# A change to a kernel

A Trainium2 kernel in raw Bass. Each change is traced through the code before it is run; then its result is given, and at the end why.

## The inputs

From the reference program:

~~~python
D_MODEL = 2048
BATCH = 1
SEQ = 512
DEPTH = 1
DEC_BATCH = 8
DEC_SEQ = 1
PAST_LEN = 1024
PAGE_SIZE = 128
HEAD_DIM = 64
N_HEADS = (D_MODEL // 2) // HEAD_DIM
N_KV = N_HEADS // 4
Q_PER_KV = N_HEADS // N_KV
ATTN_W = N_HEADS * HEAD_DIM
KV_W = 2 * N_KV * HEAD_DIM
CMP_BLOCK = 32
CMP_STRIDE = 16
CMP_R = CMP_BLOCK // CMP_STRIDE
CMP_HIDDEN = 2 * HEAD_DIM
SEL_BLOCK = 64
SEL_TOPN = 16
WINDOW = 512
SEL_Q_BLOCK = 64
WIN_Q_BLOCK = 128
SELECT_FORCE = 1.0e4
ATTN_SCALE = HEAD_DIM ** -0.5
D_INNER = D_MODEL // 2
SSM_HEAD_DIM = 64
N_SSM_HEADS = D_INNER // SSM_HEAD_DIM
N_SSM_GROUPS = 2
SSM_HEADS_PER_GROUP = N_SSM_HEADS // N_SSM_GROUPS
D_STATE = 128
CONV_W = 4
CONV_DIM = D_INNER + 2 * N_SSM_GROUPS * D_STATE
SSD_CHUNK = 256
MIX_W = ATTN_W + D_INNER
D_FF = 4 * D_MODEL
IN_SPLITS = (ATTN_W, KV_W, KV_W, KV_W, 3 * N_HEADS, D_INNER, CONV_DIM, N_SSM_HEADS)
IN_COLS = sum(IN_SPLITS)
NORM_EPS = 1e-5
kernel_name = 'nsa_ssd_parallel_hybrid_step'
~~~

The reference program's inputs, by name, type and shape:

~~~text
x_prompt: float32 [1, 512, 2048]
x_sample: float32 [8, 1, 2048]
cache_kv_cmp: float32 [1, 80, 128, 2, 4, 64]
cache_kv_sel: float32 [1, 80, 128, 2, 4, 64]
state_kv_win: float32 [1, 8, 512, 2, 4, 64]
state_conv: float32 [1, 8, 3, 1536]
state_ssm: float32 [1, 8, 16, 64, 128]
page_table: int32 [8, 8]
ln_mix: float32 [1, 2048]
w_in: float32 [1, 2048, 5184]
cmp_pe: float32 [1, 2, 32, 64]
cmp_w1: float32 [1, 2, 32, 64, 128]
cmp_b1: float32 [1, 2, 128]
cmp_w2: float32 [1, 2, 128, 64]
cmp_b2: float32 [1, 2, 64]
conv_w: float32 [1, 4, 1536]
conv_b: float32 [1, 1536]
dt_bias: float32 [1, 16]
a_log: float32 [1, 16]
d_skip: float32 [1, 16]
ssm_norm: float32 [1, 1024]
w_out: float32 [1, 2048, 2048]
ln_mlp: float32 [1, 2048]
w_up: float32 [1, 2048, 8192]
w_down: float32 [1, 8192, 2048]
ln_final: float32 [2048]
~~~

## The kernel

This version passes the check below. Parts that the changes do not touch are left out, as marked.

~~~python
from contextlib import ExitStack
import concourse.bass as bass
from concourse import mybir
F32 = mybir.dt.float32
F32R = mybir.dt.float32r
I32 = mybir.dt.int32
U32 = mybir.dt.uint32
ALU = mybir.AluOpType
ACT = mybir.ActivationFunctionType
AX = mybir.AxisListType
P = 128
D_MODEL = 2048
# ... lines 13 to 16 left out
KT = D_MODEL // P
# ... lines 18 to 35 left out
MIX = 2048
# ... lines 37 to 44 left out
PK, PN = 4, 256
N_RAW, N_SPLIT = 4, 2
# ... lines 47 to 49 left out
GD_PIECES = KT // PK
OUT_BLOCKS = D_MODEL // PN
OUT_PIECES = OUT_BLOCKS * (MIX // P // PK)
N_X = D_MODEL // PN
# ... lines 54 to 60 stand in the diff
J_X, J_GD, J_Z = 10, 16, 17
G_IN = NTILE + 1
MLP0 = OUT0 + OUT_PIECES
R_LNMIX, R_LNMLP, R_LNFIN, R_SSMN, R_CB, R_CW, R_B1, R_B2K = 0, 16, 32, 48, 56, 68, 116, 118
# ... lines 65 to 73 left out
class Part:
    def __init__(self, sem, base):
        self.sem, self.base = sem, base
    def __call__(self, n):
        return self.sem, n + self.base
def build_program(nc, i, o):
    with ExitStack() as ctx:
        def sem(name):
            return ctx.enter_context(nc.semaphore(name))
        def series(name, *parts):
            shared, base_ = sem(name), 0
            for _, count in parts:
                yield Part(shared, base_)
                base_ += count
# ... lines 88 to 96 left out
        n_dm, n_fac, n_sf, n_o, n_mix, u_lo_rdy = series("n_dve_end", ("n_dm", 1), ("n_fac", 1), ("n_sf", 1), ("n_o", 2), ("n_mix", 8), ("u_lo_rdy", 32))
# ... lines 98 to 103 left out
        f_g, f_mix, h_T, u_relu = series("f_dve_done", ("f_g", 8), ("f_mix", 8), ("h_T", 32), ("u_relu", 64))
        c_prod, r_turned, as_s, n_sc, h_bc, b_done = series("pe_done_1", ("c_prod", 16), ("r_turned", 18), ("as_s", 128), ("n_sc", 8), ("h_bc", 16), ("b_done", 400))
        c_turned, as_T, h_masked, q_used = series("pe_done_2", ("c_turned", 64), ("as_T", 96), ("h_masked", 16), ("q_used", 512))
# ... lines 107 to 112 left out
        base = nc.sbuf_base - 53200 * 4
        limit = 53200 * 4
        def at(name, shape, off, dt=F32):
            n = 4
            for s in shape[1:]:
                n *= s
            assert off + n <= limit, (name, off + n, limit)
            return nc.alloc_sbuf_tensor_at(name, shape, dt, offset=base + off)
        TILE = NT * 4
        M_CONST, M_RING = 0, 12288
        M_RAW, M_HI, M_LO = M_RING, M_RING + 16384, M_RING + 24576
        M0 = M_RING + 32768
        A0, A1, A2, A3, A4 = (M0 + n * KT * TILE for n in range(5))
# ... lines 126 to 139 left out
        h_hi = at("h_hi", [P, KT, NT], A0, F32R)
        h_lo = at("h_lo", [P, KT, NT], A1, F32R)
# ... lines 142 to 145 left out
        seg_raw = at("seg_raw", [P, STRIDE, 8, HD], A0)
        seg_ord = at("seg_ord", [P, 8, STRIDE, HD], A0 + 32768)
# ... lines 148 to 157 left out
        block = ctx.enter_context(nc.Block())
# ... lines 159 to 187 left out
        def rows(src, lo, n):
            SMALL_LOADS.append((prow[lo:lo + n, :], src))
# ... lines 190 to 197 left out
        for half in range(2):
            SMALL_LOADS.append((prow[R_B2K:R_B2K + 1, half * HD:half * HD + HD], i["cmp_b2"][0, 0:1, :]))
        SMALL_LOADS.append((w2[:], i["cmp_w2"].rearrange("a c f d -> f (a c) d")))
        SMALL_LOADS.append((b2v_bc[:], i["cmp_b2"][0, 1, :].partition_broadcast(P)))
        SMALL_LOADS.append((hpar[DT0:DT0 + NH, 0:1], i["dt_bias"].rearrange("a h -> h a")))
        SMALL_LOADS.append((hpar[DT0:DT0 + NH, 1:2], i["a_log"].rearrange("a h -> h a")))
        for half in range(2):
            SMALL_LOADS.append((dskip[half * HD:half * HD + HD, :],
                                i["d_skip"].rearrange("a (k h) -> (a h) k", h=2)[half].partition_broadcast(HD)))
        N_SMALL = len(SMALL_LOADS)
        def const_sp(e):
            pg = i["page_table"]
            e.dma_start(ptab_c[:], bass.AP(pg.tensor, 0, [[1, 16], [16, 4]]),
                        allow_slow_non_contiguous=True).then_inc(tab_ld, 16)
            e.dma_start(ptab_s[:], bass.AP(pg.tensor, 0, [[1, NB], [NB, NB]]),
# ... lines 213 to 220 left out
        def const_pool(e, ch):
            def keep(tile, op, fill, base_, cm, pattern):
                ch.settle()
                ch.step(e.affine_select(out=tile, in_=tile, compare_op=op, fill=fill, base=base_,
                                        pattern=pattern, channel_multiplier=cm))
            e.memset(prow[:], 0.0).then_inc(pool_c, 1)
            ch.step(e.iota(pidx[:, 0:1], pattern=[[0, 1]], base=0, channel_multiplier=1))
            ch.step(e.memset(sel_pg[:], 1.0))
            for x, w in enumerate((8, 16)):
# ... lines 230 to 237 left out
        def const2_pool(e, ch):
            def keep(tile, op, fill, base_, cm, pattern):
                ch.settle()
                ch.step(e.affine_select(out=tile, in_=tile, compare_op=op, fill=fill, base=base_,
# ... lines 242 to 245 left out
            ch.step(e.iota(blk_i[:], pattern=[[1, 17]], base=1, channel_multiplier=0))
# ... lines 247 to 263 left out
        def const_dve(e, ch):
# ... lines 265 to 274 left out
            e.scalar_tensor_tensor(out=idx_c[:], in0=PS[:, 2, 0:4], scalar=8.0,
                                   in1=p_mod[:, 0:1].to_broadcast([P, 4]), op0=ALU.mult, op1=ALU.add).then_inc(idx_rdy, 1)
            e.scalar_tensor_tensor(out=idx_s[:], in0=PS[:, 2, 4:12], scalar=16.0,
                                   in1=p_mod[:, 1:2].to_broadcast([P, NB]), op0=ALU.mult, op1=ALU.add).then_inc(idx_rdy, 1)
# ... lines 279 to 309 left out
        assert MF + 11648 + 4096 <= limit
        hid = at("hid", [P, 2, 8, 64], M_HI + 4096)
        hid_s = at("hid_s", [P, 2, 8, 64], M_HI)
        def compress_pool(e):
            rows_c = i["cache_kv_cmp"].rearrange("a n (s j) c g d -> (a n s) (j c g d)", j=STRIDE)
            for t in range(N_ST):
# ... lines 316 to 319 left out
                e.indirect_dma_start(
                    out=seg_raw[:].rearrange("p j c d -> p (j c d)"), out_offset=None, in_=rows_c,
                    in_offset=bass.IndirectOffsetOnAxis(ap=idx_c[:, t:t + 1], axis=0)).then_inc(seg_ld, 16)
        def compress_pe(e):
            def turn(u, half):
                t, c = divmod(u, 2)
                for g in (2 * half, 2 * half + 1):
# ... lines 327 to 337 left out
            def products(u, r):
                c = u % 2
                for j in range(8):
                    hi, lo = seg_hi[c][:, :, j, :], seg_lo[c][:, :, j, :]
                    wh, wl = w1_hi[:, c, r, j, :], w1_lo[:, c, r, j, :]
                    for n, (w, x) in enumerate(((wh, hi), (wh, lo), (wl, hi))):
# ... lines 344 to 395 left out
        def seg_low(e, u):
            for g in range(NKV):
                for h in range(2):
                    f = (u * NKV + g) * 2 + h
                    e.wait_ge(*c_ev_act(f + 1))
                    e.tensor_tensor(seg_lo[u % 2][:, g, 4 * h:4 * h + 4, :],
                                    PS[:, f % 4, :].rearrange("p (j s) -> p j s", j=4),
                                    seg_hi[u % 2][:, g, 4 * h:4 * h + 4, :].bitcast(F32),
                                    ALU.subtract).then_inc(c_ev_dve.sem, 1)
# ... lines 405 to 425 left out
        def compress_dve(e, ch):
            def outputs(t):
# ... lines 428 to 434 left out
                e.tensor_tensor(vc[0:NCMP_S, 2 * t:2 * t + 2, :].rearrange("p b (g d) -> p (b g) d", d=HD),
                                PS[0:NCMP_S, 6, :].rearrange("p (x d) -> p x d", d=HD),
                                b2v_bc[0:NCMP_S, :].unsqueeze(1).to_broadcast([NCMP_S, 8, HD]),
                                ALU.add).then_inc(c_vout, 1)
            e.wait_ge(pe_par, 3)
            for c in range(2):
                for r in range(2):
                    e.wait_ge(w1_split[0], 2 * c + r + 1)
                    e.tensor_tensor(w1_lo[:, c, r], w1[:, c, r], w1_hi[:, c, r].bitcast(F32),
                                    ALU.subtract).then_inc(w1_split[1], 1)
# ... lines 445 to 477 left out
        def x_act(e, ch):
            e.wait_ge(pool_c, 4)
            for k in range(KT):
# ... lines 481 to 484 left out
                if k in (11, 13):
                    hi_piece(e, k // 13, k // 13, 1, first=True, paired=True)
# ... lines 487 to 500 left out
        def x_dve(e, ch):
            for k in range(KT):
                e.wait_ge(*x_hi(k + 1))
                s = 2 * (k % 3)
                e.scalar_tensor_tensor(out=h_lo[:, k, :], in0=psf[:, s * 512:s * 512 + NT],
                                       scalar=pcol[:, R_LNMIX + k:R_LNMIX + k + 1],
                                       in1=h_hi[:, k, :].bitcast(F32), op0=ALU.mult,
                                       op1=ALU.subtract).then_inc(x_lo.sem, 1)
# ... lines 509 to 538 left out
        def load_piece(e, n, n0, parts, first=False):
# ... lines 540 to 542 left out
            for dst, src in parts:
                e.dma_start(dst, src).then_inc(w_land[n0 % N_RAW], 16)
# ... lines 545 to 551 left out
        def hi_piece(e, n, n0, uses, first=False, paired=False):
            e.wait_ge(w_land[n0 % N_RAW], 32 * uses)
# ... lines 554 to 558 left out
        def lo_piece(e, n, n0, paired=False):
# ... lines 560 to 563 left out
        def mul_piece(e, n, n0, bank, hi, lo, k0, first, last, tiles=2):
# ... lines 565 to 631 left out
        def proj_out(e, tile, bank, count=1):
            e.tensor_tensor(proj[:, tile], PS[:, bank:bank + 2, 0:HN], rstd_bc[:], ALU.mult).then_inc(g_out, count)
# ... lines 634 to 675 left out
        def proj_pe(e):
            def block(n, n0, bank):
                for kp in range(4):
                    e.wait_ge(*x_lo(PK * (kp + 1)))
                    mul_piece(e, n + kp, n0 + kp, bank, h_hi, h_lo, kp * PK, kp == 0, kp == 3)
# ... lines 681 to 690 left out
            with e.Fori(1, J_GD // 2) as it:
                for half in range(2):
                    e.wait_ge(g_out, it * 4 + (2 * half - 2))
# ... lines 694 to 698 left out
            with e.Fori(0, 2) as it:
                for half in range(2):
                    e.wait_ge(g_out, it * 4 + (2 * half + 2 * J_Z - 2))
# ... lines 702 to 727 left out
        def rows_copy(e, par, copy, done):
            for f, (dst, n, _) in enumerate(R_FILLS):
                if f % 2 == par:
                    e.wait_ge(*r_turned(f + 1))
                    copy(dst, PS[0:n, f % 8, :]).then_inc(done, 1)
# ... lines 733 to 768 left out
        def segments(e, same, copy, done):
            for a in range(2):
# ... lines 771 to 773 left out
                copy(dst[:, a], src[:, x]).then_inc(done, 1)
# ... lines 775 to 903 left out
        def stack_dve(e, first, end):
            for n in range(first, end):
                kind, x, y = STACKED[n]
                if kind == "q":
                    for a in range(2):
# ... lines 909 to 911 left out
                        e.scalar_tensor_tensor(out=q_st[other, h, :], in0=pt[rows_, T_Q + 4 * x + y, 0:SEQ],
                                               scalar=HD ** -0.5, in1=q_st[rows_, h, :].bitcast(F32), op0=ALU.mult,
                                               op1=ALU.subtract).then_inc(as_lo, 1)
                else:
# ... lines 916 to 919 left out
                    for to in (rows_, other):
                        e.tensor_tensor(k_ll[x][y][to, :], src, hh[rows_, :].bitcast(F32),
                                        ALU.subtract).then_inc(as_lo, 1)
# ... lines 923 to 993 left out
        def pc_normed(e, ch, g):
# ... lines 995 to 1006 left out
            e.tensor_tensor(p[:], p[:], fc.unsqueeze(2).to_broadcast([P, 16, 32]), ALU.mult).then_inc(ac_p, 1)
        def att_cmp_dve(e, ch):
            def shifted(g):
# ... lines 1010 to 1017 left out
                e.tensor_tensor(p[:], p[:], mx.unsqueeze(2).to_broadcast([P, 16, 32]), ALU.subtract).then_inc(ac_sub, 1)
# ... lines 1019 to 1234 left out
        def smp_pool(e, ch):
            e.wait_ge(n_gate, 16)
            rows_s = i["cache_kv_sel"].rearrange("a n (s j) c g d -> (a n s) (j c g d)", j=8)
            def gather(b, slot):
                e.indirect_dma_start(
                    out=SEL[slot].rearrange("p j c -> p (j c)"), out_offset=None, in_=rows_s,
                    in_offset=bass.IndirectOffsetOnAxis(ap=idx_s[:, b:b + 1], axis=0)).then_inc(n_ld[slot], 16)
# ... lines 1242 to 1246 left out
            for b in range(4, NB):
                e.wait_ge(n_v, SLOT.index(SLOT[b], 4 if b == 7 else 0) + 1)
# ... lines 1249 to 1367 left out
        def key_copy(e, b, x, copy, done):
# ... lines 1369 to 1371 left out
            copy(kT[:, gp, c0:c0 + 512], PS[:, 4 + f % 3, :]).then_inc(done, 1)
# ... lines 1373 to 1425 left out
        def smp_dve(e, ch):
# ... lines 1427 to 1467 left out
            e.tensor_tensor(drop_b[:], dropadd[:, 0:16].unsqueeze(1).to_broadcast([P, NB, 16]),
                            own_batch[:].unsqueeze(2).to_broadcast([P, NB, 16]), ALU.mult).then_inc(n_drop.sem, 1)
# ... lines 1470 to 1519 left out
        def part_factors(e, ch):
# ... lines 1521 to 1533 left out
            e.tensor_tensor(two(e_s[:, 64:96]), two(neg_m[:]), both(neg_new[:]), ALU.subtract).then_inc(n_dm.sem, 1)
# ... lines 1535 to 1559 left out
            e.tensor_tensor(sel_f[QR].rearrange("p (k a) h -> p k a h", a=2),
                            PS[QR, 0, 256:264].rearrange("p (k a) -> p k a", a=2).unsqueeze(3).to_broadcast([96, 4, 2, NH]),
                            sel_4[QR].unsqueeze(1).to_broadcast([96, 4, 2, NH]), ALU.mult).then_inc(n_sf.sem, 1)
        NC = SEQ // P
        R = slice(DT0, DT0 + NH)
# ... lines 1565 to 1629 left out
        def ssd_sp(e):
# ... lines 1631 to 1646 left out
            for x, uses in enumerate(ST_USES):
                e.wait_ge(e_st[x], 16 * uses)
# ... lines 1649 to 1655 left out
        def ssd_pool(e, ch):
            e.wait_ge(n_v, 7)
            for x, count in enumerate((3, 2, 2, 1)):
                e.wait_ge(n_ld[x], 16 * count)
# ... lines 1660 to 1667 left out
            e.affine_select(out=sel_p[R].rearrange("p k (a n) -> p k a n", a=2),
                            in_=sel_p[R].rearrange("p k (a n) -> p k a n", a=2), compare_op=ALU.is_equal,
                            fill=0.0, base=0, pattern=[[-2, 8], [-1, 2], [0, HD]],
# ... lines 1671 to 1691 left out
        def dt_one_plus(e, ch):
# ... lines 1693 to 1698 left out
            ch.step(e.tensor_tensor(na, ex, na, ALU.subtract))
# ... lines 1700 to 1703 left out
        def dt_softplus(e, ch):
            x, na, ex, _, l = (sp[n][R, :] for n in range(5))
# ... lines 1706 to 1724 left out
        def dt_last_sums(e, ch):
# ... lines 1726 to 1731 left out
            e.tensor_tensor(acs_r[R_LO, :], acs[R, :], acs_r[R, :].bitcast(F32), ALU.subtract).then_inc(d_al.sem, 1)
# ... lines 1733 to 1748 left out
        def dt_columns(e, ch):
# ... lines 1750 to 1756 left out
            e.tensor_tensor(aet[:], PS[:, 7, 256:320].rearrange("p (c h) -> p c h", h=NH), dta[:, :, 1, :],
                            ALU.subtract).then_inc(d_ae.sem, 1)
# ... lines 1759 to 1761 left out
        def xs_scaled(e, ch, half):
            x = xdt_s[half]
            e.wait_ge(*d_xsT(half + 1))
# ... lines 1765 to 1767 left out
            e.tensor_tensor(xs_t[R_MID].rearrange("p (h d) -> p h d", d=HD),
                            PS[0:NB, 7, :].rearrange("p (h d) -> p h d", d=HD),
                            dta_s[:, 8 * half:8 * half + 8].unsqueeze(2).to_broadcast([NB, 8, HD]),
                            ALU.mult).then_inc(d_xdt.sem, 1)
            e.wait_ge(*d_xdt(half + 1))
# ... lines 1773 to 1775 left out
            ch.step(e.tensor_tensor(x[R_MID], xs_t[R_MID], x[R_TOP].bitcast(F32), ALU.subtract))
        def rows_low(e, ch):
# ... lines 1778 to 1787 left out
            e.tensor_tensor(bct[R_END], bct[R_END].bitcast(F32), bct[R_TOP].bitcast(F32),
                            ALU.subtract).then_inc(e_low.sem, 1)
        def x_scaled(e, f):
            c, half = f // 2, f % 2
            e.wait_ge(*d_xT(f + 1))
            e.tensor_tensor(xdt_c(c)[:, 4 * half:4 * half + 4], by_pair(PS[:, 4 if f == 7 else 7, :]),
                            per_head(dta[:, c, 0, 8 * half:8 * half + 8]).to_broadcast([P, 4, 2, HD]),
                            ALU.mult).then_inc(d_xdt.sem, 1)
        def cb_masked(e):
            for g in range(NG):
                e.wait_ge(*d_cb(g + 1))
                e.tensor_tensor(cbm[:, g], PS[:, 6 + g, :].rearrange("p (c l) -> p c l", l=P),
                                causT[:].unsqueeze(1).to_broadcast([P, NC, P]), ALU.mult).then_inc(d_cbm.sem, 1)
        def to_end(e, c):
# ... lines 1802 to 1805 left out
            elif c >= 2:
                e.wait_ge(*d_st(2 * (c - 1)))
            e.tensor_tensor(by_pair(xdte[:, c % 2]), xdt_c(c), per_head(te[:, c, :]).to_broadcast([P, 8, 2, HD]),
                            ALU.mult).then_inc(d_xdte, 1)
        def ssd_dve(e, ch):
            for c in range(NC):
                if c:
                    e.wait_ge(d_stc, 2 * c)
                    ch.step(e.tensor_tensor(st[:, c].rearrange("p (h d) -> p h d", d=HD),
                                            st[:, c - 1].rearrange("p (h d) -> p h d", d=HD),
                                            dcb[:, c, :].unsqueeze(2).to_broadcast([P, NH, HD]), ALU.mult))
# ... lines 1817 to 1907 left out
        def xs_turn(e, half):
            e.wait_ge(*d_xa(4 * half + 4))
            if half == 0:
# ... lines 1911 to 1914 left out
            for x in range(4):
                last = e.transpose(PS[0:NB, 7, x * P:x * P + P], xa[:, 4 * half + x, SEQ:NT], ident[:])
            last.then_inc(d_xsT.sem, 1)
        def x_chunk_turn(e, f):
            c, half = f // 2, f % 2
            if f == 0:
                e.wait_ge(*d_btok(2))
            elif f < 7:
# ... lines 1923 to 1926 left out
            for x in range(4):
                last = e.transpose(PS[:, 4 if f == 7 else 7, x * P:x * P + P],
                                   xa[:, 4 * half + x, c * P:c * P + P], ident[:])
# ... lines 1930 to 1952 left out
        def ssd_pe(e):
# ... lines 1954 to 1958 left out
            def mask(h):
                e.wait_ge(*h_ebc(h + 1))
                e.matmul(PS[:, SPREAD_BANK[h % 3], :], upper_r[:],
                         ident_r[:].unsqueeze(1).to_broadcast([P, NC, P]), start=False, stop=True,
# ... lines 1963 to 1988 left out
            for k in range(NH // 2):
# ... lines 1990 to 2003 left out
                for c in range(NC):
                    cols = slice(c * P, c * P + P)
                    for x, h in enumerate(heads):
                        last = e.matmul(PS[x * HD:x * HD + HD, 4 + k % 2, cols], xdt[:, h // 2, c * P + x * HD:c * P + x * HD + HD],
                                        dec[:, h % HS, cols], start=True, stop=(c == 0))
                    if c:
                        for x, h in enumerate(heads):
# ... lines 2011 to 2045 left out
        def step_read(e, b):
# ... lines 2047 to 2050 left out
            e.tensor_tensor(grouped(tmp_s[:]), grouped(s[:]), c_row.unsqueeze(2).to_broadcast([P, NG, 4, DS]),
# ... lines 2052 to 2082 left out
        sqb = [at(f"sqb{x}", [P, 2, NT], off) for x, off in enumerate((M_RING + 16384, MF + 8192))]
        X_ACT, X_DVE = (0, 1, 2, 3, 7, 9, 11, 13, 15, KT), (4, 5, 6, 8, 10, 12, 14)
        def taken(k):
            if k in X_ACT:
                return x_act_in, X_ACT.index(k) + 1
            return x_dve_in, X_DVE.index(k) + 1
        def ssd_end_act(e, ch):
# ... lines 2090 to 2103 left out
            for n, x in enumerate(X_ACT[4:]):
# ... lines 2105 to 2126 left out
        x_r = [at(f"x_r{t}", [P, D_MODEL], off) for t, off in enumerate((A2, A2 + 8192, M_RING + 24576, MF))]
# ... lines 2128 to 2130 left out
        mix_hi = at("mix_hi", [P, KT, NT], A1, F32R)
        mix_lo = at("mix_lo", [P, KT, NT], A2, F32R)
        ssq_a = at("ssq_a", [P, NT], 4096)
        sq2 = at("sq2", [P, 2, NT], 4096 + TILE)
        y_out = at("y_out", [P, 4, D_MODEL], A1)
        ys_out = at("ys_out", [NB, D_MODEL], A2)
        ssq_f = at("ssq_f", [P, NT], A0)
# ... lines 2138 to 2158 stand in the diff
        x_act_in, x_dve_in = sem("x_act_in"), sem("x_dve_in")
        r_pe, m_hi, m_lo, o_hi, o_lo, o_sq, o_sum, o_pe, o_rms, o_rstd = (
            sem(n) for n in ("r_pe", "m_hi", "m_lo", "o_hi", "o_lo", "o_sq", "o_sum", "o_pe", "o_rms",
                             "o_rstd"))
        q_land = [Part(w_land[s], 32 * (MLP0 // N_RAW)) for s in range(N_Q)]
        q_step, q_sum = sem("q_step"), sem("q_sum")
        u_kept = sem("u_kept")
# ... lines 2166 to 2169 left out
        def x_again(e, t):
# ... lines 2171 to 2173 left out
            elif t == 3:
# ... lines 2175 to 2179 left out
        OUT_DONE = {OUT_ORDER.index((blk, 3)) + 2: blk for blk in range(OUT_BLOCKS)}
        def out_sp(e):
            e.wait_ge(*f_T(2))
            for x, (blk, kp) in enumerate(OUT_ORDER):
# ... lines 2184 to 2190 left out
        def out_pe(e):
            e.wait_ge(*taken(KT))
            e.wait_ge(*taken(X_DVE[-1]))
            for x, (blk, kp) in enumerate(OUT_ORDER):
# ... lines 2195 to 2199 left out
                elif (blk, kp) == (1, 0):
# ... lines 2201 to 2211 left out
        def out_act(e):
# ... lines 2213 to 2218 left out
            for x, uses in enumerate(ST_USES):
                e.wait_ge(e_st[x], 16 * uses)
# ... lines 2221 to 2229 left out
            for n in range(5, OUT_PIECES + 1):
                if n < OUT_PIECES:
# ... lines 2232 to 2236 left out
                elif n - 1 in OUT_DONE and OUT_DONE[n - 1] < 4:
                    pair_hi(e, OUT_DONE[n - 1])
            e.wait_ge(w_lo_rdy, OUT0 + 30)
            quad_hi(e, 0, 0)
            quad_hi(e, 1, 1)
# ... lines 2242 to 2246 left out
            quad_hi(e, 2, 2)
            pair_raw(e, 6)
            pair_hi(e, 5)
            quad_hi(e, 3, 3)
            pair_raw(e, 7)
            pair_hi(e, 6)
            quad_hi(e, 4, 0)
# ... lines 2254 to 2275 left out
        def mix_low(e, k):
            e.wait_ge(m_hi, k + 1)
            e.tensor_tensor(mix_lo[:, k, :], mixf[:, k, :], mix_hi[:, k, :].bitcast(F32), ALU.subtract).then_inc(m_lo, 1)
# ... lines 2279 to 2292 left out
        def pair_sums(e, j):
            r, b12 = x_raw7[j], x_b12[j % 2]
            e.wait_ge(*h_raw(j + 1))
            e.tensor_tensor(r[:, 6, :], b12[:], r[:, 2, :], ALU.subtract).then_inc(h_T.sem, 1)
            e.tensor_tensor(r[:, 5, :], b12[:], r[:, 0, :], ALU.subtract).then_inc(h_T.sem, 1)
            e.wait_ge(*h_T(4 * j + 1))
            e.tensor_tensor(r[:, 4, :], r[:, 6, :], r[:, 0, :], ALU.subtract).then_inc(h_T.sem, 1)
# ... lines 2300 to 2304 left out
        def pair_lo(e, j):
            e.wait_ge(o_hi, j + 1)
            e.tensor_tensor(x_lo7[j][:], x_raw7[j][:], x_hi7[j][:].bitcast(F32), ALU.subtract).then_inc(o_lo, 1)
        def out_dve(e, ch):
# ... lines 2309 to 2321 left out
            for k in range(8, 12):
                mix_low(e, k)
            lo_piece(e, OUT0 + 4, 4)
            for k in range(12, KT):
# ... lines 2326 to 2331 stand in the diff
                        residual(e, 2 * blk + m, 4 * (blk % 2) + 2 * m)
                if n - 1 in OUT_DONE and OUT_DONE[n - 1] < 4:
                    pair_sums(e, OUT_DONE[n - 1])
                if n - 2 in OUT_DONE and OUT_DONE[n - 2] < 4:
                    pair_lo(e, OUT_DONE[n - 2])
            e.wait_ge(w_used, MLP0 - 1)
            quad_lo(e, 0, 0)
            quad_lo(e, 1, 1)
# ... lines 2340 to 2342 left out
            pair_sums(e, 4)
            pair_sums(e, 5)
            pair_lo(e, 4)
            quad_lo(e, 2, 2)
# ... lines 2347 to 2352 stand in the diff
            pair_lo(e, 7)
        def residual(e, tile, bank):
            e.tensor_tensor(x_acc[:, tile], PS[:, bank:bank + 2, 0:HN], x_acc[:, tile], ALU.add).then_inc(g_out, 1)
# ... lines 2356 to 2363 stand in the diff
                else:
                    e.wait_ge(o_sum, k)
                    e.tensor_tensor(ssq_a[:], ssq_a[:], sq2[:, k % 2, :], ALU.add).then_inc(o_sum, 1)
        def load_quad(e, s, w, row, col):
# ... lines 2368 to 2384 stand in the diff
        def quad_lo(e, n, s):
            e.wait_ge(*q_hi(n + 1))
            e.tensor_tensor(q_lo7[s][:], q_raw[s][:, 0:7, :], q_hi7[s][:].bitcast(F32), ALU.subtract).then_inc(q_lo.sem, 1)
        def mul_quad(e, n, s, x, first, last, free=()):
            e.wait_ge(*q_lo(n + 1))
            for bank, (wi, xi) in enumerate(PRODUCTS):
                for at_bank, sem_, value in free:
                    if at_bank == bank:
                        e.wait_ge(sem_, value)
                wh, wl, hi, lo = q_hi7[s][:, wi, :], q_lo7[s][:, wi, :], x_hi7[x][:, xi, :], x_lo7[x][:, xi, :]
                for c, (w, v) in enumerate(((wh, hi), (wh, lo), (wl, hi))):
                    mm = e.matmul(PS[:, bank, 0:HN], w, v, start=first and c == 0, stop=last and c == 2)
                if last and bank < 5:
                    mm.then_inc(b_done.sem, 1)
            mm.then_inc(q_used.sem, 1)
# ... lines 2400 to 2404 left out
        def down_free(b):
            if isinstance(b, int) and b == 0:
                return up_free(N_U)
            r = 5 * N_U + 7 * b - 7
            return ((0, *b_read(r + 2)), (1, *b_read(r + 3)), (2, *b_read(r + 4)), (3, *b_read(r + 5)),
                    (4, *b_read(r + 6)), (5, *b_read(r + 7)))
        def mlp_pe(e):
            for j in range(N_X):
                e.wait_ge(o_lo, j + 1)
                mul_quad(e, j, j % N_Q, j, j == 0, j == N_X - 1, up_free(0) if j == 0 else ())
                if j in (3, 5):
                    rms_pe(e, j // 5)
# ... lines 2417 to 2452 stand in the diff
            e.dma_start(x_raw7[q % 8][:].rearrange("p k n -> p (k n)"), u_rows[q]).then_inc(u_ld[q % 4].sem, 16)
        def u_high(e, q):
            e.wait_ge(*u_ld[q % 4](16 * (q // 4 + 1)))
            e.activation(x_hi7[q % 8][:], x_raw7[q % 8][:], ACT.Copy).then_inc(u_hi_rdy.sem, 1)
        def u_low(e, q):
# ... lines 2458 to 2464 stand in the diff
                        stage[:, 0:7, :].rearrange("p k n -> p (k n)")).then_inc(u_kept, 16)
        def mlp_sp(e):
            def up(p, z, first=False):
                if not first:
                    e.wait_ge(*q_lo(p * N_X + (z - N_Q + 1)))
                load_quad(e, z % N_Q, w_u, z * PN, p * PN)
            for z in range(2, N_X):
# ... lines 2472 to 2503 stand in the diff
            e.wait_ge(*b_done(p * 5 + 1))
            e.activation(stage[:, 0, :], PS[:, 0, 0:HN], ACT.Copy).then_inc(b_first.sem, 1)
        def up_read(e, p):
            r = lambda n: p * 5 + n
            if not (isinstance(p, int) and p == 0):
                e.wait_ge(u_kept, p * 16)
            e.wait_ge(*b_first(p + 1))
            e.wait_ge(*b_done(r(3)))
            e.tensor_tensor(stage[:, 7, :], stage[:, 0, :], PS[:, 2, 0:HN], ALU.subtract).then_inc(b_read.sem, 1)
            e.wait_ge(*b_read(r(1)))
            e.tensor_tensor(stage[:, 2, :], stage[:, 7, :], PS[:, 1, 0:HN], ALU.add).then_inc(b_read.sem, 1)
            e.wait_ge(*b_read(r(2)))
            e.wait_ge(*b_done(r(4)))
            e.tensor_tensor(stage[:, 1, :], stage[:, 2, :], PS[:, 3, 0:HN], ALU.add).then_inc(b_read.sem, 1)
            e.wait_ge(*b_done(r(5)))
            e.wait_ge(*b_read(r(3)))
            e.tensor_tensor(stage[:, 2:8:5, :], stage[:, 2:8:5, :],
                            PS[:, 4, 0:HN].unsqueeze(1).to_broadcast([P, 2, HN]), ALU.add).then_inc(b_read.sem, 1)
            e.wait_ge(*q_used(p * N_X + N_X))
            e.wait_ge(*b_read(r(4)))
            e.tensor_tensor(stage[:, 0:8:7, :], stage[:, 0:8:7, :], PS[:, 5:7, 0:HN], ALU.add).then_inc(b_read.sem, 1)
        def up_relu(e, p):
            e.wait_ge(*b_read(p * 5 + 5))
            for h, rows_ in enumerate((slice(0, 2), slice(2, 8, 5))):
                e.scalar_tensor_tensor(out=stage[:, rows_, :], in0=stage[:, rows_, :], scalar=0.0,
                                       in1=rstd_bc[:, h].unsqueeze(1).to_broadcast([P, 2, HN]), op0=ALU.max,
                                       op1=ALU.mult).then_inc(u_relu.sem, 1)
        def up_square(e, p):
            e.wait_ge(*u_relu(p * 2 + 2))
            e.activation(stage[:, 0:3, :], stage[:, 0:3, :], ACT.Square).then_inc(u_sq.sem, 1)
            e.activation(stage[:, 7, :], stage[:, 7, :], ACT.Square).then_inc(u_sq.sem, 1)
        def up_sums(e, p):
            e.wait_ge(*u_sq(p * 2 + 2))
            e.tensor_tensor(stage[:, 6, :], stage[:, 7, :], stage[:, 2, :], ALU.subtract).then_inc(u_T.sem, 1)
            e.wait_ge(*u_T(p * 3 + 1))
            e.tensor_tensor(stage[:, 4:6, :], stage[:, 6:8, :],
                            stage[:, 0, :].unsqueeze(1).to_broadcast([P, 2, HN]), ALU.subtract).then_inc(u_T.sem, 1)
            e.wait_ge(*u_T(p * 3 + 2))
# ... lines 2542 to 2576 stand in the diff
            e.wait_ge(*b_done(d + 1))
            if first:
                e.tensor_copy(s[:], PS[:, 0, 0:HN]).then_inc(b_read.sem, 1)
            else:
                e.tensor_tensor(s[:], s[:], PS[:, 0, 0:HN], ALU.add).then_inc(b_read.sem, 1)
            e.tensor_tensor(x[:, 0], x[:, 0], PS[:, 0, 0:HN], ALU.add).then_inc(b_read.sem, 1)
            e.wait_ge(*b_done(d + 2))
            e.tensor_tensor(x[:, 2:4], x[:, 2:4], twice(1), ALU.add).then_inc(b_read.sem, 1)
            e.wait_ge(*b_done(d + 3))
            e.wait_ge(*b_read(r + 1))
            e.tensor_tensor(s[:], s[:], PS[:, 2, 0:HN], ALU.subtract).then_inc(b_read.sem, 1)
            e.wait_ge(*b_done(d + 4))
            e.wait_ge(*b_read(r + 3))
            e.tensor_tensor(x[:, 2], x[:, 2], PS[:, 3, 0:HN], ALU.add).then_inc(b_read.sem, 1)
            e.wait_ge(*b_done(d + 5))
            e.tensor_tensor(x[:, 1:4:2], x[:, 1:4:2], twice(4), ALU.add).then_inc(b_read.sem, 1)
            e.wait_ge(*q_used(n0 + size))
            e.wait_ge(*b_read(r + 6))
            e.tensor_tensor(x[:, 0:2], x[:, 0:2], PS[:, 5:7, 0:HN], ALU.add).then_inc(b_read.sem, 1)
            if last:
                e.wait_ge(*b_read(r + 7))
                e.tensor_tensor(x[:, 1:4], x[:, 1:4], s[:].unsqueeze(1).to_broadcast([P, 3, HN]),
# ... lines 2599 to 2636 stand in the diff
        def final_act(e, blk):
            for k in (2 * blk, 2 * blk + 1):
                e.wait_ge(g_out, G_LAST + k + 1)
                e.wait_ge(o_sum, KT + k - 1)
                e.activation(sq_f[:, k % 2, :], xf[:, k, :], ACT.Square).then_inc(o_sq, 1)
                e.activation(xf[:, k, :], xf[:, k, :], ACT.Copy,
                             scale=pcol[:, R_LNFIN + k:R_LNFIN + k + 1]).then_inc(y_0rdy, 1)
        def final_pool(e, m):
            for k in (2 * m, 2 * m + 1):
                e.wait_ge(o_sq, KT + k + 1)
                if k == 0:
                    e.tensor_copy(ssq_f[:], sq_f[:, 0, :]).then_inc(o_sum, 1)
                else:
                    e.wait_ge(o_sum, KT + k)
                    e.tensor_tensor(ssq_f[:], ssq_f[:], sq_f[:, k % 2, :], ALU.add).then_inc(o_sum, 1)
# ... lines 2652 to 2655 left out
        def y_done(t, q):
            f = max(Y_FILLS.index((t, x)) for x in range(q + 1))
# ... lines 2658 to 2660 left out
        def final_pe(e):
# ... lines 2662 to 2670 left out
            e.wait_ge(*b_read(5 * N_U + 7 * len(BLOCKS) - 2))
# ... lines 2672 to 2683 left out
        def final_out(e, par, copy, done):
            for f, (t, q) in enumerate(Y_FILLS):
                if f % 2 == par:
# ... lines 2687 to 2689 left out
                    copy(dst, PS[0:n, f % 6, :], y_rstd[0:n, t:t + 1]).then_inc(done, 1)
# ... lines 2691 to 2720 left out
        @block.sync
        def _(e):
# ... lines 2723 to 2734 left out
        @block.gpsimd
        def _(e):
# ... lines 2737 to 2746 left out
        @block.scalar
        def _(e):
# ... lines 2749 to 2767 left out
        @block.vector
        def _(e):
# ... lines 2770 to 2786 left out
        @block.tensor
        def _(e):
# ... lines 2789 to 2829 left out
~~~

## The check

Each version is built for the chip and then run in the instruction-level simulator with its race detector on. The run must end, and the outputs must be finite and agree with the reference within bounds. A version can fail by a data race, a semaphore race, a deadlock, NaN or inf, wrong values, a read of memory that it has not written, or a refusal by the build. The simulator fills memory that was never written with NaN and refuses most reads of bytes that still belong to an earlier tile.

## Change 1, to the kernel above

~~~diff
--- before.py
+++ after.py
@@ -54,7 +54,8 @@
 N_U = DFF // PN
 Q_UP = N_U * N_X
 Q_ALL = 2 * Q_UP
-CHUNKS = ((0, 4), (4, 4), (8, 6), (14, 6), (20, 6), (26, 6))
+FIRST_ENDS = (2, 2, 3, 4, 5, 6, 7, 8)
+LATE_ENDS = {28: 28, 29: 28, 30: 28}
 PRODUCTS = ((0, 0), (6, 6), (4, 4), (2, 3), (5, 5), (1, 1), (3, 2))
 OUT0 = IN_PIECES + GD_PIECES
 C_X = C_Z + DI
@@ -2138,21 +2139,29 @@
         sq_f = at("sq_f", [P, 2, NT], A0 + TILE)
         XB = HN * 4
         OPS = 14592
-        X_AT = (A0, A0 + OPS, A4, A4 + OPS, A1, A1 + OPS, A1 + 2 * OPS, A1 + 3 * OPS)
+        X_AT = (A0, A0 + OPS, A4 + 4096, A4 + 4096 + OPS, A1, A1 + OPS, A1 + 2 * OPS, A1 + 3 * OPS)
         x_hi7 = [at(f"x_hi7_{s}", [P, 7, HN], off, F32R) for s, off in enumerate(X_AT)]
         x_lo7 = [at(f"x_lo7_{s}", [P, 7, HN], off + OPS // 2, F32R) for s, off in enumerate(X_AT)]
         x_raw7 = [at(f"x_raw7_{s}", [P, 7, HN], off + OPS // 2) for s, off in enumerate(X_AT)]
         x_b12 = [at(f"x_b12_{s}", [P, HN], off) for s, off in enumerate((10336, A4 + 2 * OPS + 4096))]
         N_Q = 4
-        q_raw = [at(f"q_raw{s}", [P, 8, P], off)
-                 for s, off in enumerate((A0 + 2 * OPS, A4 + 2 * OPS, A1 + 4 * OPS, A1 + 4 * OPS + 4096))]
         assert A1 + 4 * OPS + 8192 <= A3 and A4 + 2 * OPS + 4096 + XB <= limit
         q_hi7 = [at(f"q_hi7_{s}", [P, 7, P], M_RING + 128 + 3584 * s, F32R) for s in range(N_Q)]
         q_lo7 = [at(f"q_lo7_{s}", [P, 7, P], M_HI + off, F32R) for s, off in enumerate((0, 8192, 4096, 12288))]
         stage = at("stage", [P, 8, HN], 4096)
+        q_far = at("q_far", [P, (A4 - A0 - 2 * OPS) // 4 + 1024], A0 + 2 * OPS)
+        q_near = at("q_near", [P, 2, 8, P], A1 + 4 * OPS)
+        eight = lambda ap: ap.rearrange("p (a n) -> p a n", a=8)
+        q_raw = [eight(q_far[:, 0:1024]), eight(q_far[:, (A4 - A0 - 2 * OPS) // 4:(A4 - A0 - 2 * OPS) // 4 + 1024]),
+                 q_near[:, 0], q_near[:, 1]]
+        def q_two(half, first, count, step=1):
+            part = list(q_far[:].ap[0]) if half == 0 else list(q_near[:].ap[0])
+            t, apart = (q_far, (A4 - A0 - 2 * OPS) // 4) if half == 0 else (q_near, 1024)
+            pat = [part, [apart, 2], [step * P, count], [1, P]]
+            return bass.AP(t[:].tensor, first * P, pat)
         s_acc = [at(f"s_acc{m}", [P, HN], off)
-                 for m, off in enumerate((1536, 1536 + 1056, M_RING + 14464, A4 + 2 * OPS + 4096,
-                                          4096, 5152, 6208, 7264))]
+                 for m, off in enumerate((7264, 1536, 1536 + 1056, M_RING + 14464, A4 + 2 * OPS + 4096,
+                                          4096, 5152, 6208))]
         x_quad = x_acc[:].rearrange("p (m a) h n -> p m (a h) n", a=2)
         u_rows = nc.dram_tensor("u_rows", (N_U, P, 7 * HN), F32, kind="Internal").ap()
         xr_ld = sem("xr_ld")
@@ -2326,6 +2335,8 @@
                 mix_low(e, k)
             for n in range(5, OUT_PIECES):
                 lo_piece(e, OUT0 + n, n)
+                if n == OUT_PIECES - 1:
+                    sums_dve(e, 0, 0)
                 if n in OUT_DONE:
                     blk = OUT_DONE[n]
                     for m in range(2):
@@ -2347,6 +2358,7 @@
             pair_sums(e, 6)
             pair_lo(e, 5)
             quad_lo(e, 3, 3)
+            sums_dve(e, 0, 2)
             pair_sums(e, 7)
             pair_lo(e, 6)
             quad_lo(e, 4, 0)
@@ -2356,8 +2368,7 @@
         def out_pool(e):
             for k in range(KT):
                 if k == KT - 2:
-                    quad_sums(e, 0, 0, 1)
-                    quad_sums(e, 1, 1, 1)
+                    sums_pool(e, 0)
                 e.wait_ge(o_sq, k + 1)
                 if k == 0:
                     e.tensor_copy(ssq_a[:], sq2[:, 0, :]).then_inc(o_sum, 1)
@@ -2368,17 +2379,26 @@
             for x, places in enumerate((slice(0, 8, 7), slice(1, 3))):
                 e.dma_start(q_raw[s][:, places, :], w[bass.ds(row + x * P, P), bass.ds(col, PN)]
                             .rearrange("p (a n) -> p a n", a=2)).then_inc(q_land[s].sem, 16)
-        def quad_sums(e, n, s, uses):
-            r = q_raw[s]
-            e.wait_ge(*q_land[s](32 * uses))
-            e.tensor_tensor(r[:, 6, :], r[:, 7, :], r[:, 0, :], ALU.subtract).then_inc(q_step, 1)
-            e.wait_ge(q_step, 2 * n + 1)
-            e.tensor_tensor(r[:, 4:6, :], r[:, 6:8, :], r[:, 2, :].unsqueeze(1).to_broadcast([P, 2, P]),
-                            ALU.add).then_inc(q_step, 1)
-            e.wait_ge(q_step, 2 * n + 2)
-            e.tensor_tensor(r[:, 3, :], r[:, 1, :], r[:, 4, :], ALU.subtract).then_inc(q_sum, 1)
-        def quad_hi(e, n, s):
-            e.wait_ge(q_sum, n + 1)
+        def two_sums(e, half, uses, done, base):
+            for s in (2 * half, 2 * half + 1):
+                e.wait_ge(*q_land[s](32 * uses))
+            e.tensor_tensor(q_two(half, 6, 1), q_two(half, 7, 1), q_two(half, 0, 1), ALU.subtract).then_inc(done, 1)
+            e.wait_ge(done, base + 1)
+            e.tensor_tensor(q_two(half, 4, 2), q_two(half, 6, 2), q_two(half, 2, 2, step=0), ALU.add).then_inc(done, 1)
+            e.wait_ge(done, base + 2)
+            e.tensor_tensor(q_two(half, 3, 1), q_two(half, 1, 1), q_two(half, 4, 1), ALU.subtract).then_inc(done, 1)
+        SUMS_DVE = (0, 2, 3)
+        def sums_dve(e, p, d):
+            two_sums(e, d % 2, p * 2 + (d // 2 + 1), q_sum, p * 9 + 3 * SUMS_DVE.index(d))
+        def sums_pool(e, p):
+            two_sums(e, 1, p * 2 + 1, q_step, p * 3)
+        def quad_hi(e, n, s, p=None, z=None):
+            if p is None:
+                p, z = n // 8, n % 8
+            if z // 2 == 1:
+                e.wait_ge(q_step, p * 3 + 3)
+            else:
+                e.wait_ge(q_sum, p * 9 + (3 * SUMS_DVE.index(z // 2) + 3))
             if not isinstance(n, int) or n >= N_Q:
                 e.wait_ge(*q_used(n - N_Q + 1))
             e.activation(q_hi7[s][:], q_raw[s][:, 0:7, :], ACT.Copy).then_inc(q_hi.sem, 1)
@@ -2417,36 +2437,33 @@
             with e.Fori(1, N_U) as p:
                 for j in range(N_X):
                     mul_quad(e, p * N_X + j, j % N_Q, j, j == 0, j == N_X - 1, up_free(p) if j == 0 else ())
-            b0, n0 = 0, Q_UP
-            for q0, size in CHUNKS:
-                def block(b, n, s0):
-                    for j in range(size):
-                        e.wait_ge(*u_lo_rdy(q0 + j + 1))
-                        mul_quad(e, n + j, (s0 + j) % N_Q, (q0 + j) % 8, j == 0, j == size - 1,
-                                 down_free(b) if j == 0 else ())
-                step = 1 if size % N_Q == 0 else 2
-                if q0 == 0:
-                    block(0, n0, 0)
-                with e.Fori(1 if q0 == 0 else 0, N_X // step) as it:
-                    for m in range(step):
-                        block(it * step + (b0 + m), it * (step * size) + (n0 + m * size), m * size)
-                b0, n0 = b0 + N_X, n0 + N_X * size
-        BLOCKS = []
-        for q0_, size_ in CHUNKS:
-            for m_ in range(N_X):
-                BLOCKS.append((q0_, size_, m_, Q_UP + N_X * q0_ + m_ * size_))
-        ENDED = {first + 4: m for q, _, m, first in BLOCKS if m and q == CHUNKS[-1][0]}
-        QUADS = [(q + j, m) for q, size, m, _ in BLOCKS for j in range(size)]
-        def u_free_after(q):
-            if q < 8:
-                return Q_UP - N_X + q
-            q0, size = next((a, k) for a, k in CHUNKS if a <= q - 8 < a + k)
-            return Q_UP + N_X * q0 + (N_X - 1) * size + (q - 8 - q0)
-        U_AT = (248, 249, 251, 252, 257, 262, 267, 272, 289, 294, 299, 304, 316, 317, 325, 330,
-                362, 363, 364, 365, 373, 378, 410, 411, 412, 413, 421, 426, 458, 459, 460, 461)
-        assert len(U_AT) == N_U and all(U_AT[q] >= u_free_after(q) for q in range(N_U))
+            for b, (m, q0, size, n0) in enumerate(BLOCKS):
+                for j in range(size):
+                    n, q = n0 + j, q0 + j
+                    if n == NEED[q]:
+                        e.wait_ge(*u_lo_rdy(q + 1))
+                    mul_quad(e, n, n % N_Q, q % 8, j == 0, j == size - 1, down_free(b) if j == 0 else ())
+        BLOCKS, ended_, n_ = [], [0] * N_X, Q_UP
+        for s_ in range(N_U + N_X - 1):
+            m_ = (s_ + 1) % N_X
+            end_ = FIRST_ENDS[s_] if s_ < N_X else LATE_ENDS.get(s_, min(s_ + 1, N_U))
+            BLOCKS.append((m_, ended_[m_], end_ - ended_[m_], n_))
+            n_ += end_ - ended_[m_]
+            ended_[m_] = end_
+        assert n_ == Q_ALL and ended_ == [N_U] * N_X and [x[0] for x in BLOCKS[-N_X:]] == list(range(N_X))
+        QUADS = [(q0_ + j, m_) for m_, q0_, size_, _ in BLOCKS for j in range(size_)]
+        NEED = [Q_UP + next(x for x, (a, _) in enumerate(QUADS) if a == q) for q in range(N_U)]
+        FREE = [Q_UP - N_X + q if q < 8 else Q_UP + max(x for x, (a, _) in enumerate(QUADS) if a == q - 8)
+                for q in range(N_U)]
+        LD_AT = [max(FREE[q] + 1, NEED[q] - 10) for q in range(N_U)]
+        for q in range(1, N_U):
+            LD_AT[q] = max(LD_AT[q], LD_AT[q - 1] + 1)
+        HI_LAG, LO_LAG = 4, 5
+        assert all(LD_AT[q] + LO_LAG < NEED[q] for q in range(N_U))
+        ENDS = {n0_ + size_ - 1: b_ for b_, (_, _, size_, n0_) in enumerate(BLOCKS)}
+        FINAL_AT = {n0_ + size_ + 1: m_ for m_, _, size_, n0_ in BLOCKS[-N_X:]}
         def u_load(e, q):
-            e.wait_ge(*q_used(u_free_after(q) + 1))
+            e.wait_ge(*q_used(FREE[q] + 1))
             e.wait_ge(u_kept, 16 * (q + 1))
             if q >= 4:
                 e.wait_ge(*u_hi_rdy(q - 3))
@@ -2458,7 +2475,6 @@
             e.wait_ge(*u_hi_rdy(q + 1))
             e.tensor_tensor(x_lo7[q % 8][:], x_raw7[q % 8][:], x_hi7[q % 8][:].bitcast(F32),
                             ALU.subtract).then_inc(u_lo_rdy.sem, 1)
-        LD_LAG, HI_LAG, LO_LAG = 8, 6, 7
         def u_store(e, p):
             e.wait_ge(*u_T(3 * p + 3))
             e.dma_start(u_rows[bass.ds(p, 1)].rearrange("a p n -> (a p) n"),
@@ -2472,32 +2488,21 @@
                 if z == 2:
                     e.wait_ge(w_used, MLP0)
                 up(0, z, first=z < N_Q)
-            for z in range(N_X):
-                up(1, z)
-            with e.Fori(2, N_U) as p:
+            with e.Fori(1, N_U) as p:
                 for z in range(N_X):
                     up(p, z)
-                    if z == 5:
-                        u_store(e, p - 2)
             for x, (q, m) in enumerate(QUADS):
                 n = Q_UP + x
                 e.wait_ge(*q_lo(n - N_Q + 1))
                 load_quad(e, n % N_Q, w_d, q * PN, m * PN)
-                if x in (5, 13):
-                    u_store(e, N_U - 2 + x // 13)
-                if n - LD_LAG in U_AT:
-                    u_load(e, U_AT.index(n - LD_LAG))
         def mlp_pool(e):
-            quad_sums(e, 2, 2, 1)
-            quad_sums(e, 3, 3, 1)
-            with e.Fori(1, (Q_ALL - 48) // N_Q) as it:
-                for s in range(N_Q):
-                    quad_sums(e, it * N_Q + s, s, it + 1)
-            for n in range(Q_ALL - 48, Q_ALL):
-                quad_sums(e, n, n % N_Q, n // N_Q + 1)
-                if n - 4 in ENDED:
-                    final_pool(e, ENDED[n - 4] - 1)
-            final_pool(e, N_X - 2)
+            with e.Fori(1, Q_ALL // 8 - 6) as p:
+                sums_pool(e, p)
+            for i in range(Q_ALL - 48 - 2, Q_ALL + 8):
+                if i + 4 < Q_ALL and (i + 4) % 8 == 2:
+                    sums_pool(e, (i + 4) // 8)
+                if i - 1 in FINAL_AT and FINAL_AT[i - 1] < N_X - 1:
+                    final_pool(e, FINAL_AT[i - 1])
         def up_first(e, p):
             if not (isinstance(p, int) and p == 0):
                 e.wait_ge(u_kept, p * 16)
@@ -2542,35 +2547,43 @@
             e.tensor_tensor(stage[:, 3, :], stage[:, 1, :], stage[:, 4, :], ALU.add).then_inc(u_T.sem, 1)
         def mlp_act(e):
             for n in range(5, N_X + 3):
+                if n == N_X + 2:
+                    up_first(e, 0)
                 quad_hi(e, n, n % N_Q)
                 if n in (7, 9):
                     rms_act(e, n // 9)
-            up_first(e, 0)
             def up(p, body=None):
                 for z in range(N_X):
-                    n = p * N_X + (z + 3)
-                    quad_hi(e, n, (z + 3) % N_Q)
-                    if z == 0:
+                    if z == 3:
+                        u_store(e, p - 1)
+                    elif z == 7:
+                        up_first(e, p)
+                    quad_hi(e, p * N_X + (z + 3), (z + 3) % N_Q, p + (z + 3) // 8, (z + 3) % 8)
+                    if z == 2:
                         up_square(e, p - 1)
                     if body:
-                        body(n)
-                up_first(e, p)
-            def u_ops(n):
-                if n - HI_LAG in U_AT:
-                    u_high(e, U_AT.index(n - HI_LAG))
+                        body(p * N_X + z)
+            def u_ops(i):
+                if i in LD_AT:
+                    u_load(e, LD_AT.index(i))
+                if i - HI_LAG in LD_AT:
+                    u_high(e, LD_AT.index(i - HI_LAG))
             with e.Fori(1, N_U - 1) as p:
                 up(p)
             up(N_U - 1, u_ops)
-            for n in range(Q_UP + 3, Q_ALL):
-                quad_hi(e, n, n % N_Q)
-                if n == Q_UP + 3:
+            for i in range(Q_UP, Q_ALL):
+                if i == Q_UP + 3:
+                    u_store(e, N_U - 1)
+                if i + 3 < Q_ALL:
+                    quad_hi(e, i + 3, (i + 3) % N_Q)
+                if i == Q_UP + 2:
                     up_square(e, N_U - 1)
-                u_ops(n)
-                if n in ENDED:
-                    final_act(e, ENDED[n] - 1)
+                u_ops(i)
+                if i in FINAL_AT:
+                    final_act(e, FINAL_AT[i])
             final_act(e, N_X - 1)
         def down_read(e, b, first, last):
-            q0, size, m, n0 = BLOCKS[b]
+            m, q0, size, n0 = BLOCKS[b]
             r, d = 5 * N_U + 7 * b, 5 * N_U + 5 * b
             x, s = x_quad[:, m], s_acc[m]
             twice = lambda bank: PS[:, bank, 0:HN].unsqueeze(1).to_broadcast([P, 2, HN])
@@ -2599,38 +2612,57 @@
                                 ALU.add).then_inc(g_out, 2)
         def mlp_dve(e):
             for n in range(5, N_X + 3):
+                if n == N_X + 2:
+                    up_read(e, 0)
                 quad_lo(e, n, n % N_Q)
-            up_read(e, 0)
+                if n == 5:
+                    sums_dve(e, 0, 3)
+                elif n == 7:
+                    sums_dve(e, 1, 0)
             e.wait_ge(o_rms, 2)
             e.reciprocal(rstd_bc[:], rstd_bc[:]).then_inc(o_rstd, 1)
             e.wait_ge(o_rstd, 1)
-            up_relu(e, 0)
             def up(p, body=None):
                 for z in range(N_X):
-                    n = p * N_X + (z + 3)
-                    quad_lo(e, n, (z + 3) % N_Q)
-                    if z == 1:
+                    if z == 0:
+                        sums_dve(e, p, 2)
+                    elif z == 7:
+                        up_read(e, p)
+                    quad_lo(e, p * N_X + (z + 3), (z + 3) % N_Q)
+                    if z == 0:
+                        up_relu(e, p - 1)
+                    elif z == 2:
                         up_sums(e, p - 1)
+                        sums_dve(e, p, 3)
+                    elif z == 4:
+                        sums_dve(e, p + 1, 0)
                     if body:
-                        body(n)
-                up_read(e, p)
-                up_relu(e, p)
-            def u_ops(n):
-                if n - LO_LAG in U_AT:
-                    u_low(e, U_AT.index(n - LO_LAG))
+                        body(p * N_X + z)
+            def u_ops(i):
+                if i - LO_LAG in LD_AT:
+                    u_low(e, LD_AT.index(i - LO_LAG))
             with e.Fori(1, N_U - 1) as p:
                 up(p)
             up(N_U - 1, u_ops)
-            for b, (q0, size, m, n0) in enumerate(BLOCKS):
-                for n in range(n0 + 3, n0 + size + 3):
-                    if n < Q_ALL:
-                        quad_lo(e, n, n % N_Q)
-                        if n == Q_UP + 4:
-                            up_sums(e, N_U - 1)
-                        u_ops(n)
-                if b == 4:
-                    e.wait_ge(u_kept, 16 * N_U)
-                down_read(e, b, q0 == 0, q0 == CHUNKS[-1][0])
+            for i in range(Q_UP, Q_ALL):
+                b, d = ENDS.get(i), i // 2 + 2
+                if i == Q_UP:
+                    sums_dve(e, d // 4, d % 4)
+                elif b is not None:
+                    if b == 0:
+                        e.wait_ge(*u_relu(2 * N_U))
+                    elif b == 4:
+                        e.wait_ge(u_kept, 16 * N_U)
+                    down_read(e, b, b < N_X, b >= N_U - 1)
+                if i + 3 < Q_ALL:
+                    quad_lo(e, i + 3, (i + 3) % N_Q)
+                if i == Q_UP:
+                    up_relu(e, N_U - 1)
+                elif i == Q_UP + 2:
+                    up_sums(e, N_U - 1)
+                if i > Q_UP and i % 2 == 0 and d % 4 != 1 and 2 * d < Q_ALL:
+                    sums_dve(e, d // 4, d % 4)
+                u_ops(i)
         y_0rdy, y_T, y_ev_a, y_ev_d, y_rs, y_col, y_ld = (
             sem(n) for n in ("y_0rdy", "y_T", "y_ev_a", "y_ev_d", "y_rs", "y_col", "y_ld"))
         G_LAST = G_MLP0
~~~

### Trace

1. The hunks, in order.
- Constants: `CHUNKS` gives way to `FIRST_ENDS`, `LATE_ENDS`.
- `X_AT[2:4]` move up 4096; `q_raw` becomes views of `q_far`, `q_near`; `q_two` spans two slots; `s_acc` is rotated.
- `out_dve`: adds `sums_dve(0,0)`, `sums_dve(0,2)`.
- `out_pool`: `sums_pool(0)` at k=14.
- `two_sums`: new counts on `q_sum`, `q_step`; new `quad_hi` waits.
- `mlp_pe`: `BLOCKS`, `NEED`, `FREE`, `LD_AT`, `ENDS`, `FINAL_AT`.
- `LD_LAG` dropped.
- `mlp_sp` loses `u_store`, `u_load` with their waits; `mlp_pool` does quads 8p+2, 8p+3 only.
- `mlp_act` gains `u_store`, `u_load`; `down_read` unpacking.
- `mlp_dve` is reordered.

2. Space. N_U=32, Q_UP=256, Q_ALL=512. NT and HN are left out; NT=520, HN=260 fit OPS//2=7296 ≥ 7280. Then A0=45056, A4=178176. `q_far` starts at 74240 with 25984+1024 elements and ends at A4+4096=182272, where slot 2 starts. `x_lo7[3]` ends at 196864+7296+7280=211440; `x_b12[1]` runs 211456 to 212496 ≤ 212800. It fits.

3. Is `q_two` legal? Dim 0 is the tensor's own partition step. The Trainium skill, "SBUF — State Buffer", says later dims step along the partition and a step of 32768 elements fails; 25984 is below it. The highest element is 25984+1023, inside the row. Rows 0, 7, 1, 2 are written by `load_quad` through `q_far`/`q_near`; rows 6, 4, 5, 3 are written before they are read, with `done` waits between. Pool touches only `q_near`, in SBUF. The earlier users of A4..A4+4096 and the guard on the quad 1 load in `out_sp` are left out.

4. `q_sum` counts. DVE order: (0,0), (0,2), (0,3), (1,0); each `up(p)`: (p,2), (p,3), (p+1,0). Down: i=256 gives d=130=(32,2), 258 (32,3), 260 (33,0), 262 skipped, last i=506 (63,3). This matches bases 9p, 9p+3, 9p+6. Uses: d=0 2p+1, d=2 and d=3 2p+2, Pool 2p+1, equal to n//4+1. Pool runs p=0, 1..57, then i=462..502 gives 58..63. No pair is missed.

5. Overwrite of rows 3 to 6: the load of quad n waits `q_lo(n-3)`, `quad_lo` waits `q_hi`, and `two_sums` waits both `q_land`. Readers of quad n-4 are finished.

6. Cycle at k=14? Pool needs `o_sq` 14, then quads 2, 3, loaded after `w_used` MLP0. ACT's `quad_hi(2)` waits `q_step` 3. In the old order `quad_hi(0)` needed sums made at k=14, so square 13 stands before `quad_hi(0)` on ACT; that position is unchanged. `quad_hi(0)` now needs `q_sum` 3, made after `lo_piece(OUT0+31)`, whose ACT side sits in the loop above `quad_hi(0)`. `sums_dve(0,2)` needs `q_lo(1)`, `q_lo(2)`, issued earlier. The printed lines give no cycle.

7. Up loop, trip p. z=0: loads 8p+4, 8p+5 need `q_lo(8p+2)`, done. z=2: loads 8p+6, 8p+7 need `q_lo(8p+4)`, quad 8p+3, done at z=0. z=4: needs `q_lo(8p+6)`, done at z=2. `up_relu(p-1)` (DVE z=0) precedes `up_square` (ACT z=2), `up_sums` (DVE z=2), `u_store` (ACT z=3, `u_T(3p)`). `up_first(p)` and `up_read(p)` at z=7 wait `u_kept` 16p before rewriting `stage`, and need quad 8p+7, whose `quad_lo` went out at z=4. Store p is issued after `up_first(p)` has seen 16p, so one store is in flight on `u_kept`.

8. `BLOCKS` as (m, q range, n0): (1,0-1,256), (2,0-1,258), (3,0-2,260), (4,0-3,263), (5,0-4,267), (6,0-5,272), (7,0-6,278), (0,0-7,285), (1,2-8,293), then size 8 from 300 to s=27 (4,20-27,444); (5,21-27,452), (6,22-27,459), (7,23-27,465), (0,24-31,470), 478, 485, 491, 496, 500, 504, (7,28-31,508). It ends at 512 with m=0..7 last; the assert holds. `b_done` reaches 160+195=355 ≤ 400. `first` is b<8, one per m; `last` is b≥31.

9. `NEED`: 256, 257, 262, 266, 271, 277, 284, 292, 299, 307, +8 each to 451, then 474..477. `FREE`: 248..255, 285, 286, 300, +8 each to 444 at q=28, 452, 459, 465. `LD_AT`: 249, 250, 252, 256, 261, 267, 274, 282, 289, 297, ..., 441, 464, 465, 466, 467. Tightest asserts: 254<256, 255<257, 472<477.

10. `u_load` on ACT could block on its own `u_high(q-4)`, since the load comes first within an i. That needs LD[q] ≤ LD[q-4]+4. q=4: 261 against 253; q=31: 467 against 445. Never. `q_used(FREE+1)` is met, since `quad_hi(i+3)` already waited for quad i-1 ≥ FREE. The slot rewrite is closed by that wait, the `u_rows` read by `u_kept`; store 31 goes out at i=259. `u_low(q)` sits at LD+5 < NEED, ahead of any `down_read` that depends on it.

11. Down loop. `down_read(b)` at i=end needs quad i, whose `quad_lo` went out at i-3. Sums for i+4, i+5 at even i need `q_lo(i+2)`, done, and precede `quad_lo(i+4)` at i+1. `down_free(b)` waits only on block b-1's read, which does not wait on later quads.

12. `s_acc`. b=0 writes m=1 at 1536 one trip after `up_relu(31)`; `e.wait_ge(*u_relu(2 * N_U))` orders them. The address of `rstd_bc` is left out. m=5, 6, 7, 0 at 4096..8304 lie in `stage` (4096..12416) and are first written at b=4..7, behind `u_kept` 512. m=3 at M_RING+14464 starts where `q_hi7[3]` ends (128+14336). m=4 reuses `x_b12[1]`, dead since the out phase.

13. Final phase. `FINAL_AT`: 479, 486, 492, 497, 501, 505, 509, 513. `sq_f` and `ssq_f` lie in `x_hi7[0]`, holding q=24, last read by quad 470. `final_act(0)` waits `g_out` from `down_read(31)`, which waited `q_used(478)`; Pool writes after `o_sq`. Pool order: final 0 at 480, sums 61 at 486, final 1 at 487, final 2 at 493, sums 62 at 494, final 3 at 498, sums 63 at 502. Final 2 needs ACT at i=492, while ACT needs quad 498 only at i=495; final 3 needs i=497, ACT needs quad 506 at i=503. `final_act(m)` waits for final m-1, which follows ACT's earlier trip. 513 is outside the loop, so block 7 runs once.

14. No fault follows from the printed lines. The riskiest new access is DVE's strided write through `q_far` into the moved slot at A4; in steady state `q_land` and `q_lo(n - N_Q + 1)` close it, and its first load's guard is left out. Next is the `s_acc` write at 1536, closed by `u_relu(64)`. The version is expected to pass.

Verdict before the run: it passes the check (chance of passing: 77 in 100).

### Result

The version passed the check. It also gave the right result on a Trainium2 chip.

## Why change 1 passed

A near version read memory that it had not written, or went out of bounds:

~~~text
RuntimeError: Attempt to read data for sbuf tensor q_far_311 (id: 268) accessed memory that's potentially conflicting with
  - q_raw0_298 (line 121, 
~~~

From that version to this one:

~~~diff
--- before.py
+++ after.py
@@ -2146,6 +2146,4 @@
         x_b12 = [at(f"x_b12_{s}", [P, HN], off) for s, off in enumerate((10336, A4 + 2 * OPS + 4096))]
         N_Q = 4
-        q_raw = [at(f"q_raw{s}", [P, 8, P], off)
-                 for s, off in enumerate((A0 + 2 * OPS, A4, A1 + 4 * OPS, A1 + 4 * OPS + 4096))]
         assert A1 + 4 * OPS + 8192 <= A3 and A4 + 2 * OPS + 4096 + XB <= limit
         q_hi7 = [at(f"q_hi7_{s}", [P, 7, P], M_RING + 128 + 3584 * s, F32R) for s in range(N_Q)]
@@ -2154,4 +2152,7 @@
         q_far = at("q_far", [P, (A4 - A0 - 2 * OPS) // 4 + 1024], A0 + 2 * OPS)
         q_near = at("q_near", [P, 2, 8, P], A1 + 4 * OPS)
+        eight = lambda ap: ap.rearrange("p (a n) -> p a n", a=8)
+        q_raw = [eight(q_far[:, 0:1024]), eight(q_far[:, (A4 - A0 - 2 * OPS) // 4:(A4 - A0 - 2 * OPS) // 4 + 1024]),
+                 q_near[:, 0], q_near[:, 1]]
         def q_two(half, first, count, step=1):
             part = list(q_far[:].ap[0]) if half == 0 else list(q_near[:].ap[0])
@@ -2649,5 +2650,7 @@
                     sums_dve(e, d // 4, d % 4)
                 elif b is not None:
-                    if b == 4:
+                    if b == 0:
+                        e.wait_ge(*u_relu(2 * N_U))
+                    elif b == 4:
                         e.wait_ge(u_kept, 16 * N_U)
                     down_read(e, b, b < N_X, b >= N_U - 1)
~~~

The weak point is `q_two`, which builds its access pattern on `q_far` or `q_near`, while `load_quad` writes `q_raw[s][:, places, :]`. The deciding rule comes from the check and the message: the simulator refuses most reads of bytes that still belong to another tensor.

In the near version `q_raw` was four separate `at(f"q_raw{s}", ...)` tensors. `q_raw0` sat at `A0 + 2 * OPS`, where `q_far` starts. The DMA wrote rows 0, 7, 1 and 2 as `q_raw0`, and `two_sums` read them as `q_far`, hence `q_far_311` "potentially conflicting with" `q_raw0_298`. The instruction is not named. It is likely the first subtract of `sums_dve(e, 0, 0)`, reading `q_two(half, 7, 1)` and `q_two(half, 0, 1)`.

The original kernel had such separate tensors too. There `quad_sums` took `r = q_raw[s]`, so writer and reader shared a name.

The line that keeps this version right is `q_raw = [eight(q_far[:, 0:1024]), ...`. Slots 0 and 1 are views of `q_far` at elements 0 and `(A4 - A0 - 2 * OPS) // 4`, the `apart` of `q_two`; slots 2 and 3 are `q_near[:, 0]` and `q_near[:, 1]`. Loads, sums, `quad_hi` and `quad_lo` then use one name per pair. The addresses and `q_land` waits are the same in both versions, so that refusal is likely the checker's alone; no chip run of the near version is shown. The diff's other hunk adds `e.wait_ge(*u_relu(2 * N_U))` before block 0's read. The message does not concern it, and the two runs do not show whether the near version would also have failed without it.

The trace in hindsight. Step 3 decided it: rows 0, 7, 1, 2 are written "through `q_far`/`q_near`", the names `two_sums` reads. Step 14 named the `q_far` access as riskiest but closed it with ordering waits; the near version failed on the tensor name.

Resting on left-out lines: step 2 (NT=520 and HN=260 were guessed), step 3 (earlier users of A4..A4+4096, the guard on the quad 1 load), step 6 (the position of square 13 on ACT, inferred), step 12 (the address of `rstd_bc`). The pass settles that the build accepts the layout and the cross-slot step, that no race was reported at A4 or 1536, and that the out phase has no cycle.

To carry over. When a change adds a tensor or hand-built access pattern that spans existing SBUF buffers so that one instruction covers several, check that every write whose data it reads goes through that same tensor. If the bytes were last written through a separately allocated tensor at the same address, the simulator refuses most such reads, whatever waits order them.
